# Two transformer layers with attention, pooling, convolution branches and routed experts

A Trainium2 kernel in raw Bass, and a series of changes to it. Each change is traced through the code, then its result is given.

A loop over two layers runs one hand-synchronised block per engine, and a `multi_engine_barrier` at the end of each layer clears the semaphores from `cleared_from` to `cleared_to`. The tensor engine computes projections, scores and transposes into three rotating PSUM pairs of `accf`, and the `plan` list with `freed_by` names the count that frees each pair. The vector engine orders its own dependent steps through `link`, which raises `dve_step` and waits for the running number in `chained[0]`. The branches are merged by gated products and adds, normalised, and routed to 16 experts, two per trip of an 8-trip loop. The gpsimd queue gathers each expert's rows from `x1_scr` and scatter-adds the results into `y_acc`, before a second layer norm.

## The inputs

The reference program's inputs, by name, type and shape:

~~~text
x_prompt: float32 [1, 128, 1024]
x_sample: float32 [1, 512, 1024]
cache_na_k: float32 [1, 2, 128, 8, 64]
cache_na_v: float32 [1, 2, 128, 8, 64]
cache_gqa_k: float32 [1, 2, 128, 2, 64]
cache_gqa_v: float32 [1, 2, 128, 2, 64]
c: float32 [1, 1024]
c_ctx: float32 [1024]
w_ada: float32 [2, 1024, 6144]
b_ada: float32 [2, 6144]
w_in: float32 [2, 1024, 8448]
na_rpb: float32 [2, 8, 15, 31]
qn_g: float32 [2, 64]
kn_g: float32 [2, 64]
conv_w: float32 [2, 3, 512]
conv_b: float32 [2, 512]
pool_w: float32 [2, 4, 128, 128]
pool_scale: float32 [2, 512]
w_branch: float32 [2, 4, 512, 1024]
w_out: float32 [2, 1024, 1024]
ln1_g: float32 [2, 1024]
ln1_b: float32 [2, 1024]
ln2_g: float32 [2, 1024]
ln2_b: float32 [2, 1024]
w_router: float32 [2, 1024, 16]
w_gate: float32 [2, 16, 1024, 1024]
w_up: float32 [2, 16, 1024, 1024]
w_down: float32 [2, 16, 1024, 1024]
~~~

## The kernel

This version passes the check below. Parts that the changes do not touch are left out, as marked.

~~~python
from contextlib import ExitStack
from types import SimpleNamespace
import numpy as np
import concourse.bass as bass
from concourse import mybir
F32 = mybir.dt.float32
BF16 = mybir.dt.bfloat16
U32 = mybir.dt.uint32
ALU = mybir.AluOpType
ACT = mybir.ActivationFunctionType
AX = mybir.AxisListType
P = 128
BANK = 512
D = 1024
DK = D // P
DEPTH = 2
LAT, CTX, PAST = 512, 128, 128
TOK = LAT + CTX
NT = TOK // P
NLT = LAT // P
GW = 64
GR = LAT // GW
HD = 64
NH = 8
KVH = 2
BW = 512
BK = BW // P
WIN_R, WIN_C = 8, 16
NE = 16
FF = 1024
FK = FF // P
CAP_L = 2 * LAT // NE
CAP_C = 2 * CTX // NE
CAP = CAP_L + CAP_C
POOL_WINDOWS = (2, 4, 8, 16)
THETA = 10000.0
EPS = 1e-6
ALPHA = float((2 * DEPTH) ** 0.25)
QSCALE = HD ** -0.5
QC = P // GR
NB = GW // QC
KC = 32
KEY_COL = [min(max(QC * b - WIN_C // 2, 0), GW - KC) for b in range(NB)]
BIAS_W = KC + QC
BIAS_AT = [KEY_COL[b] - QC * b + QC for b in range(NB)]
NWIN = GR * KC
NA_KEYS = NWIN + PAST
MASKED = -(2.0 ** 99)
RING = 4
SLOT = DK * BANK
ADA_SLOTS = 12
MAIN = ["q", "k", "v", "gq", "gkv", "pool", "cc", "ch", "cb"]
SLOTS = [("ada", i) for i in range(ADA_SLOTS)] + [(m, 0) for m in MAIN]
# ... lines 54 to 57 left out
NSEQ = (len(SLOTS) + RING - 1) // RING * RING
PER_EXPERT = 6
EXPERTS_IN_BODY = 2
BODY_SLOTS = PER_EXPERT * EXPERTS_IN_BODY
assert BODY_SLOTS % RING == 0
def slot_of(key):
    s = SLOTS.index(key)
    return s % RING, s // RING
def uses_before_experts(r):
    return len([n for n in range(len(SLOTS)) if n % RING == r])
ATT = [(kind, b, h) for kind in ("na", "gqa") for b in range(NB + 1) for h in range(NH)]
NATT = len(ATT)
NBLK = NATT // NH
NA_UNITS = NATT // 2
def build_program(nc, x_sample, x_prompt, cna_k, cna_v, cg_k, cg_v, cond, small, w_ada, w_main, w_gkv,
# ... lines 73 to 75 left out
    with ExitStack() as ctx:
        def sb(name, shape, dt=F32):
            return ctx.enter_context(nc.sbuf_tensor(name, shape, dt))
        def sem(name):
            return ctx.enter_context(nc.semaphore(name))
# ... lines 81 to 122 left out
            def __init__(self, arena, size):
                self.arena, self.size, self.at = arena, size, 0
            def take(self, *dims):
                n = int(np.prod(dims))
                a = self.arena[:, self.at:self.at + n]
                self.at += n
                assert self.at <= self.size, (self.at, self.size)
                if len(dims) == 2:
                    a = a.rearrange("p (a b) -> p a b", a=dims[0])
                if len(dims) == 3:
                    a = a.rearrange("p (a b c) -> p a b c", a=dims[0], b=dims[1])
                return a
# ... lines 135 to 145 left out
        PW = 8 + LAT + 8 + 8 + CTX + 8
# ... lines 147 to 182 left out
        acc = [ctx.enter_context(nc.psum_tensor(f"acc{i}", [P, 2, BANK], F32)) for i in range(4)]
        accf = [a[:, :, :].rearrange("p a b -> p (a b)") for a in acc]
        o_bank, ot_bank = acc[3][:, 0, :], acc[3][:, 1, :]
        v_scr = nc.dram_tensor("v_scr", [LAT, BW], F32, kind="Internal").ap()
        gate_scr = nc.dram_tensor("gate_scr", [16, P], F32, kind="Internal").ap()
        x1_scr = nc.dram_tensor("x1_scr", [TOK, D], F32, kind="Internal").ap()
        y_acc = nc.dram_tensor("y_acc", [TOK, D], F32, kind="Internal").ap()
        def out_rows(t):
            return y_sample[0, t * P:(t + 1) * P, :] if t < NLT else y_prompt[0, :, :]
        def bc(ap, *dims):
            return bass.AP(ap.tensor, ap.offset, [list(ap.ap[0])] + [list(d) for d in dims])
        consts_in = sem("consts_in")
        x_copied = sem("x_copied")
        const_ready = sem("const_ready")
        gather_done = sem("gather_done")
        scatter_done = sem("scatter_done")
        cleared_from = sem("cleared_from")
        slot_full = [sem(f"slot_full{r}") for r in range(RING)]
        x_in = [sem(f"x_in{i}") for i in range(2)]
        xin_in = [sem(f"xin_in{i}") for i in range(2)]
        x1_out = [sem(f"x1_out{i}") for i in range(2)]
        zin_in = [sem(f"zin_in{i}") for i in range(2)]
        x2_out = [sem(f"x2_out{i}") for i in range(2)]
        names = """cond_in small_in param_in ada_done silu_ready xt_full xt_copied mod_ready h_ready
            gateT_full gateT_copied gate_out gate1_in ln1_in
            q_full q_copied k_full k_copied kcache_in kc_full kc_copied ks_full ks_copied
            v_full v_copied vscr_out vwin_in cachev_in state_out
            g_full g_copied ss_ready std_ready gtok_ready gt_full gt_copied
            gc_dup gc_full gc_copied pool_full pool_ready mix_full mix_copied
            c_full c_copied ch_full u_ready cb_full conv_ready bias_in
            scores_full rowmax_ready probs_ready pt_full pt_copied_act pt_copied_dve
            pv_done o_copied ot_full ot_copied
            logit_full sig_ready proj_full merged_add prod_done
            y_full z_free var_ready std1_ready x1_ready xa_ready x1T_full xmT_ready
            r_full negl_ready el_ready aff_ready affT_full affT_copied topk_ready sel_full sel_ready
            sel_cur xsT_full xsT_ready gate_half gate_full silu_done up_half up_full hdn_ready
            down_half down_full
            yeT_ready ye_full ye_ready ye_free ln2_in var2_ready std2_ready
            x2_ready dve_step dve_loop pool_turn""".split()
        S = {n: sem(n) for n in names}
        cleared_to = sem("cleared_to")
        s = SimpleNamespace(**S)
        plan, freed_by = [], {}
        def unit(key, semaphore, count):
            freed_by[key] = (semaphore, count)
            plan.append(key)
        for t in range(NT):
            unit(("xt", t), s.xt_copied, t + 1)
        unit(("ada",), s.mod_ready, 1)
        unit(("gateT",), s.gateT_copied, 1)
        for f in range(BK):
            unit(("q", f), s.q_copied, 2 * f + 2)
        for f in range(BK):
            unit(("k", f), s.k_copied, f + 1)
        unit(("kc",), s.kc_copied, 1)
        unit(("ks",), s.ks_copied, 1)
        for t in range(NT):
            unit(("v", t), s.v_copied, t + 1)
        for t in range(NT + 1):
            if t < NT:
                unit(("g", t), s.g_copied, 2 * t + 2)
            if t >= 1:
                unit(("gt", t - 1), s.gt_copied, 2 * (t - 1) + 2)
        unit(("gc",), s.gc_copied, 1)
        for f in range(4):
            unit(("pool", f), s.pool_ready, 2 * f + 1)
        for f in range(BK):
            unit(("cc", f), s.c_copied, f + 1)
        for f in range(4):
            unit(("mix", f), s.mix_copied, f + 1)
        for f in range(BK):
            unit(("ch", f), s.u_ready, f + 1)
        for f in range(BK):
            unit(("cb", f), s.conv_ready, f + 1)
        unit(("S", 0), s.probs_ready, 1)
        for a in range(NATT):
            if a + 1 < NATT:
# ... lines 260 to 267 left out
        for t in range(NT + 3):
# ... lines 269 to 274 left out
            if 1 <= t < NT + 1:
                unit(("x1T", t - 1), s.xmT_ready, DK * t)
        unit(("sel",), s.sel_ready, 2)
        at = {key: n for n, key in enumerate(plan)}
        def pair(key):
            return at[key] % 3
        def released(key):
            kind, n = key
            return {"ada": (s.ada_done, n + 1), "q": (s.q_full, BK), "k": (s.k_full, BK), "v": (s.v_full, NT),
                    "gq": (s.g_full, NT), "gkv": (s.g_full, NT), "pool": (s.pool_full, BK),
                    "cc": (s.c_full, BK), "ch": (s.ch_full, BK), "cb": (s.cb_full, BK),
                    "gate": (s.logit_full, 4 * n + 4), "wb": (s.proj_full, 4 * n + 4),
                    "wo": (s.y_full, NT)}[kind]
        part_done = [s.gate_half, s.gate_full, s.up_half, s.up_full, s.down_half, s.down_full]
        def key_tiles(a):
            kind, b, _ = ATT[a]
            return 1 if b == NB else (NA_KEYS if kind == "na" else LAT + PAST) // P
        def value_tile(a, j):
            kind, b, h = ATT[a]
            if kind == "na":
                cols = slice(h * HD, (h + 1) * HD)
                return vctx[:, cols] if b == NB else vwin[:, 2 * b + j, cols] if j < 2 else vcache[:, cols]
            g = h // (NH // KVH)
            tile = NT - 1 if b == NB else j if j < NLT else NT
            return gv[:, tile, g * HD:(g + 1) * HD]
        def bias_of(h, b):
            last = bias[:, h, GR - 1, BIAS_W - 1 - BIAS_AT[b]:BIAS_W - BIAS_AT[b]]
            return bc(last, (-BIAS_W, GR), (-1, KC))
        def group_cols(g):
            return slice(0, LAT) if g == 0 else slice(LAT, TOK)
        with nc.Block() as block:
            @block.sync
            def _(sp):
                sp.dma_start(y_sample[0], x_sample[0]).then_inc(x_copied, 16)
                sp.dma_start(y_prompt[0], x_prompt[0]).then_inc(x_copied, 16)
                sp.dma_start(ident[:], ident_in).then_inc(consts_in, 16)
                sp.dma_start(mask_f, mask_in).then_inc(consts_in, 16)
                sp.dma_start(rope[:], rope_in).then_inc(consts_in, 16)
                sp.dma_start(corr[:], corr_in).then_inc(consts_in, 16)
                sp.wait_ge(x_copied, 32)
            @block.vector
            def _(dve):
                nc.vector.memset(eps[:], EPS).then_inc(const_ready, 1)
                dve.wait_ge(consts_in, 64)
                nc.vector.tensor_copy(ident_b[:], ident[:]).then_inc(const_ready, 1)
                nc.vector.tensor_copy(mask_b[:].rearrange("p a b -> p (a b)"), mask_f).then_inc(const_ready, 1)
                dve.wait_ge(const_ready, 3)
        with nc.Fori(0, DEPTH) as layer:
            with nc.Block() as block:
# ... lines 324 to 359 left out
                    def refill(i, n):
                        e, ahead = n // PER_EXPERT, n + RING
                        sp.wait_ge(part_done[n % PER_EXPERT], i * EXPERTS_IN_BODY + (e + 1))
                        sp.dma_start(ring[:, n % RING, :],
                                     w_exp[layer, i * EXPERTS_IN_BODY + ahead // PER_EXPERT, ahead % PER_EXPERT])\
                            .then_inc(slot_full[n % RING], 16)
# ... lines 366 to 372 left out
                def _(pe):
                    def acquire(key):
                        n = at[key]
                        if n >= 3:
                            pe.wait_ge(*freed_by[plan[n - 3]])
                        return accf[n % 3]
                    def arrived(key):
                        r, use = slot_of(key)
                        pe.wait_ge(slot_full[r], 16 * (use + 1))
                        return ring[:, r, :]
                    def feature_major(key, w, stride, col, n_k, rhs):
                        out = acquire(key)
                        for lo, hi, group in ((0, LAT, 0), (LAT, TOK, 1)):
                            for k in range(n_k):
                                mm = nc.tensor.matmul(out[:, lo:hi], w[:, k * stride + col:k * stride + col + P],
                                                      rhs(k, group), start=(k == 0), stop=(k == n_k - 1))
                        return mm
                    def h_cols(k, g):
                        return hT[:, k, group_cols(g)]
# ... lines 392 to 462 left out
                    mm.then_inc(s.gc_full, 1)
                    for key, full in (("pool", s.pool_full), ("cc", s.c_full)):
                        w = arrived((key, 0))
                        for f in range(BK):
                            feature_major((key, f), w, BANK, f * P, DK, h_cols).then_inc(full, 1)
                    pe.wait_ge(s.param_in, 48)
                    for f in range(4):
                        pe.wait_ge(s.pool_ready, 2 * f + 2)
                        feature_major(("mix", f), poolw[:, f, :], 0, 0, 1,
                                      lambda k, g: br[:, 3, f, group_cols(g)]).then_inc(s.mix_full, 1)
# ... lines 473 to 517 left out
                    def turn_block(j):
                        pe.wait_ge(s.o_copied, j + 1)
                        if j:
                            pe.wait_ge(s.ot_copied, j)
                        for f in range(BK):
                            mm = nc.tensor.transpose(ot_bank[:, f * P:(f + 1) * P], otok[:, j % 2, f * P:(f + 1) * P],
                                                     ident[:])
                        mm.then_inc(s.ot_full, 1)
# ... lines 526 to 538 left out
                    def branch_cols(n):
                        def rhs(k, g):
                            if n == 0 and g == 0:
                                return br[:, 0, k, 0:LAT].rearrange("p (b i r) -> p r b i", b=NB, i=QC)
                            return br[:, n, k, group_cols(g)]
                        return rhs
# ... lines 545 to 547 left out
                    for gi in range(2 * 4):
# ... lines 549 to 551 left out
                        for d in range(4):
                            g = 4 * gi + d
                            feature_major(("L", g), wl, BANK, d * P, DK, h_cols).then_inc(s.logit_full, 1)
                            feature_major(("B", g), wb, BANK, d * P, BK, branch_cols(n)).then_inc(s.proj_full, 1)
                    pe.wait_ge(s.merged_add, 2 * 4 * 4 - 2 * 4)
                    pe.wait_ge(s.prod_done, 4 * DK)
                    wo = [arrived(("wo", j)) for j in range(2)]
# ... lines 559 to 589 left out
                    def part_waits(i, j, part):
                        n = PER_EXPERT * j + part
                        r = n % RING
                        pe.wait_ge(slot_full[r], i * (16 * BODY_SLOTS // RING)
                                   + 16 * (uses_before_experts(r) + n // RING + 1))
                        return ring[:, r, :]
# ... lines 596 to 605 left out
                    def turn_rows(layer_, i, j):
                        pe.wait_ge(gather_done, layer_ * (16 * (NE + 1)) + i * (16 * EXPERTS_IN_BODY) + 16 * (j + 1))
                        for k in range(DK):
                            mm = nc.tensor.transpose(acc[3][:, k // 4, (k % 4) * CAP:(k % 4 + 1) * CAP],
                                                     xs[:, j % 2, k * P:(k + 1) * P], ident[0:CAP, 0:CAP])
                        mm.then_inc(s.xsT_full, 1)
                    pe.wait_ge(s.sel_ready, 2)
                    with pe.Fori(0, NE // EXPERTS_IN_BODY) as i:
                        for j in range(EXPERTS_IN_BODY):
# ... lines 615 to 631 left out
                def _(act):
# ... lines 633 to 717 left out
                    act.wait_ge(s.mix_full, 4)
                    act.wait_ge(s.pool_ready, 8)
                    for r in range(GR):
                        for rr in range(GR):
# ... lines 722 to 725 left out
                    def exps(a):
                        n = key_tiles(a) * P
                        act.wait_ge(s.rowmax_ready, a + 1)
                        if a >= 2:
                            act.wait_ge(s.pt_full, a - 1)
                        nc.scalar.activation(probs[:, a % 2, 0:n], accf[pair(("S", a))][:, 0:n], ACT.Exp,
                                             bias=negmax[:, a:a + 1], accum_out=sums[:, a:a + 1])\
                            .then_inc(s.probs_ready, 1)
                    def block_out(j):
                        kind, b, _ = ATT[j * NH]
                        act.wait_ge(s.ot_full, j + 1)
                        dst = (qT if kind == "na" else gqT)[:, :, b * P:(b + 1) * P]
                        nc.scalar.activation(dst, ot_bank.rearrange("p (f n) -> p f n", f=BK), copy)\
                            .then_inc(s.ot_copied, 1)
# ... lines 740 to 769 left out
                    def load_x(t):
                        if t >= 2:
                            act.wait_ge(s.z_free, t - 1)
                        act.dma_start(xin[:, t % 2, :], out_rows(t)).then_inc(xin_in[t % 2], 16)
# ... lines 774 to 776 left out
                    for t in range(NT + 2):
# ... lines 778 to 792 left out
                        if 1 <= t < NT + 1:
# ... lines 794 to 797 left out
                            for k in range(DK):
                                nc.scalar.activation(xmT[:, (t - 1) % 2, k, :],
                                                     accf[pair(("x1T", t - 1))][:, k * P:(k + 1) * P], ACT.Identity,
                                                     scale=mod[:, g, 32 + k:33 + k], bias=mod[:, g, 24 + k:25 + k])\
                                    .then_inc(s.xmT_ready, 1)
                    act.sem_inc(s.silu_done, 1)
                    act.sem_inc(s.ye_ready, 1)
                    act.wait_ge(s.xa_ready, NT)
                    for n, dst in ((2, lng), (3, lnb)):
# ... lines 807 to 822 left out
                    for t in range(NT):
                        act.wait_ge(s.var2_ready, t + 1)
                        nc.scalar.activation(std[:, 1, t:t + 1], mv[:, 1, t, 1:2], ACT.Sqrt, bias=eps[:, 0:1])\
                            .then_inc(s.std2_ready, 1)
                        act.wait_ge(s.x2_ready, t + 1)
                        act.dma_start(out_rows(t), x1[:, t % 2, :]).then_inc(x2_out[t % 2], 16)
                        if t + 2 < NT:
# ... lines 830 to 833 left out
                def _(dve):
                    v = nc.vector
                    chained = [0]
                    def link(ins):
                        chained[0] += 1
                        ins.then_inc(s.dve_step, 1)
                        dve.wait_ge(s.dve_step, chained[0])
                    dve.wait_ge(s.small_in, 16)
                    dve.wait_ge(s.ada_done, ADA_SLOTS)
# ... lines 843 to 847 left out
                    sc = bc(mod[:, 0, 8:16], (48, 2), (24, 2), (1, 8))
                    v.tensor_scalar(sc, sc, 1.0, None, ALU.add).then_inc(s.dve_step, 1)
                    chained[0] += 1
                    v.tensor_copy(gate_cols.rearrange("p (k g) -> p k g", g=2),
                                  mod[:, :, 16:24].rearrange("p g k -> p k g")).then_inc(s.mod_ready, 1)
                    dve.wait_ge(s.dve_step, chained[0])
                    dve.wait_ge(s.xt_copied, NT)
                    for k in range(DK):
                        for g in range(2):
                            x = hT[:, k, group_cols(g)]
                            v.tensor_scalar(x, x, mod[:, g, 8 + k:9 + k], mod[:, g, k:k + 1], ALU.mult, ALU.add)\
                                .then_inc(s.h_ready, 1)
                    def duplicate(dst, src):
                        return v.tensor_copy(dst.rearrange("p (g c n) -> p g c n", g=KVH, c=2),
                                             bc(src, (HD, KVH), (0, 2), (1, HD)))
                    dve.wait_ge(s.param_in, 48)
                    for t in range(NT):
                        x = gtok[:, t % 2, 0:640]
                        dve.wait_ge(s.g_copied, 2 * t + 2)
                        link(v.tensor_tensor(t1, x, x, ALU.mult))
                        v.tensor_reduce(qk_ss[:, t, :], t1.rearrange("p (h d) -> p h d", d=HD), AX.X, ALU.add)\
                            .then_inc(s.ss_ready, 1)
                        dve.wait_ge(s.std_ready, t + 1)
                        link(v.reciprocal(qk_rstd[:, t, :], qk_std[:, t, :]))
                        xh = x.rearrange("p (h d) -> p h d", d=HD)
                        link(v.tensor_tensor(xh, xh, bc(qk_rstd[:, t, :], (1, 10), (0, HD)), ALU.mult))
                        link(v.tensor_tensor(xh[:, 0:NH, :], xh[:, 0:NH, :], bc(gain[:, 0, :], (0, NH), (1, HD)), ALU.mult))
                        link(v.tensor_tensor(xh[:, NH:10, :], xh[:, NH:10, :], bc(gain[:, 1, :], (0, KVH), (1, HD)), ALU.mult))
                        if t < NLT:
                            link(v.tensor_tensor(t1.rearrange("p (h d) -> p h d", d=HD), xh,
                                                 bc(rope[:, t, 0, :], (0, 10), (1, HD)), ALU.mult))
                            link(v.tensor_tensor(t2.rearrange("p (h d) -> p h d", d=HD), xh,
                                                 bc(rope[:, t, 1, :], (0, 10), (1, HD)), ALU.mult))
                            x4, c4, s4 = (z.rearrange("p (h q n) -> p h q n", h=20, q=2) for z in (x, t1, t2))
                            link(v.tensor_tensor(x4[:, :, 0, :], c4[:, :, 0, :], s4[:, :, 1, :], ALU.subtract))
                            link(v.tensor_tensor(x4[:, :, 1, :], s4[:, :, 0, :], c4[:, :, 1, :], ALU.add))
                        if t >= 2:
                            dve.wait_ge(s.gt_full, t - 1)
                        duplicate(kdup[:, t % 2, :], x[:, BW:BW + P]).then_inc(s.gtok_ready, 1)
                    dve.wait_ge(s.kcache_in, 32)
                    dve.wait_ge(s.gt_full, NT - 1)
                    duplicate(kdup[:, NT % 2, :], g_cached).then_inc(s.gc_dup, 1)
                    dve.wait_ge(s.xt_full, NT)
                    dve.wait_ge(s.vscr_out, 16)
                    for i in range(3):
                        link(v.memset(pu[i], 0.0))
                    for f, win in enumerate(POOL_WINDOWS):
                        dve.wait_ge(s.pool_full, f + 1)
                        if f:
                            dve.wait_ge(s.pool_ready, 2 * f)
                        a = accf[pair(("pool", f))]
                        u, wa, wb = pu[0], pu[1], pu[2]
                        link(v.tensor_copy(u[:, 8:8 + LAT], a[:, 0:LAT]))
                        v.tensor_copy(u[:, 24 + LAT:24 + TOK], a[:, LAT:TOK]).then_inc(s.pool_ready, 1)
                        dve.wait_ge(s.pool_ready, 2 * f + 1)
                        link(v.tensor_tensor(wa[:, 1:PW], u[:, 0:PW - 1], u[:, 1:PW], ALU.add))
                        cur, other, step, lo = wa, wb, 1, 1
                        while 2 * step < win:
                            lo += step
                            link(v.tensor_tensor(other[:, lo:PW - lo + 1], cur[:, lo - step:PW - lo + 1 - step],
                                                 cur[:, lo + step:PW - lo + 1 + step], ALU.add))
                            cur, other, step = other, cur, 2 * step
                        for at0, n in ((8, LAT), (24 + LAT, CTX)):
                            e = bc(cur[:, at0:at0 + 1], (n - 8, 2), (1, 8))
                            link(v.tensor_tensor(e, e, corr[:, f, :].rearrange("p (a b) -> p a b", a=2), ALU.mult))
                        for at0, n, o in ((8, LAT, 0), (24 + LAT, CTX, LAT)):
                            ins = v.scalar_tensor_tensor(out=br[:, 3, f, o:o + n], in0=cur[:, at0:at0 + n],
                                                         scalar=1.0 / win, in1=u[:, at0:at0 + n],
                                                         op0=ALU.mult, op1=ALU.subtract)
                            if o == 0:
                                link(ins)
                        ins.then_inc(s.pool_ready, 1)
                    for f in range(BK):
                        dve.wait_ge(s.c_copied, f + 1)
                        dve.wait_ge(s.ch_full, f + 1)
                        v.tensor_tensor(br[:, 2, f, :], accf[pair(("ch", f))][:, 0:TOK], br[:, 2, f, :], ALU.mult)\
                            .then_inc(s.u_ready, 1)
                    dve.wait_ge(s.state_out, 64)
                    for f in range(BK):
                        dve.wait_ge(s.u_ready, f + 1)
                        if f:
                            dve.wait_ge(s.conv_ready, f)
                        u = br[:, 2, f, :]
                        tap = [smallp[:, 48 + 3 * f + j:49 + 3 * f + j] for j in range(3)]
                        link(v.tensor_scalar(conv_y, u, tap[1], smallp[:, 60 + f:61 + f], ALU.mult, ALU.add))
                        for lo, hi in ((0, LAT), (LAT, TOK)):
                            link(v.scalar_tensor_tensor(out=conv_y[:, lo + 1:hi], in0=u[:, lo:hi - 1], scalar=tap[0],
                                                        in1=conv_y[:, lo + 1:hi], op0=ALU.mult, op1=ALU.add))
# ... lines 936 to 945 left out
                        if kind == "na" and b < NB:
                            if a == 0:
                                dve.wait_ge(s.bias_in, 16 * GR * GR)
                            win = out[:, 0:NWIN].rearrange("p (r c) -> p r c", c=KC)
                            link(v.tensor_tensor(win, win, bias_of(h, b), ALU.add))
                        link(v.reduce_max(rowmax[:, a:a + 1], out[:, 0:n], AX.X))
                        v.tensor_scalar(negmax[:, a:a + 1], rowmax[:, a:a + 1], -1.0, None, ALU.mult)\
                            .then_inc(s.rowmax_ready, 1)
                    def block_norm(j):
                        dve.wait_ge(s.pv_done, NH * (j + 1))
                        link(v.reciprocal(rsum[:, NH * j:NH * (j + 1)], sums[:, NH * j:NH * (j + 1)]))
                        if j >= 2:
                            dve.wait_ge(s.ot_full, j - 1)
                        v.tensor_tensor(otok[:, j % 2, :].rearrange("p (h d) -> p h d", d=HD),
                                        o_bank.rearrange("p (h d) -> p h d", d=HD),
                                        bc(rsum[:, NH * j:NH * (j + 1)], (1, NH), (0, HD)), ALU.mult)\
                            .then_inc(s.o_copied, 1)
                    maxima(0)
                    for a in range(NATT):
                        if a + 1 < NATT:
                            maxima(a + 1)
                        if a >= NA_UNITS:
                            n = key_tiles(a) * P
                            dve.wait_ge(s.pt_full, a + 1)
                            dve.wait_ge(s.pv_done, a - 1)
                            v.tensor_copy(pT[:, a % 2, 0:n], accf[pair(("T", a))][:, 0:n]).then_inc(s.pt_copied_dve, 1)
                        if a % NH == NH - 1:
                            block_norm(a // NH)
                    dve.wait_ge(s.ot_full, NBLK)
                    added = 0
                    for g in range(4 * DK):
                        n, d = (g // 4) % 4, 4 * (g // 16) + g % 4
                        a = accf[pair(("B", g))][:, 0:TOK]
                        dve.wait_ge(s.sig_ready, g + 1)
                        dve.wait_ge(s.proj_full, g + 1)
                        if n == 0:
                            v.tensor_tensor(merged[:, d, :], a, sg[:, g % 2, :], ALU.mult).then_inc(s.prod_done, 1)
                            continue
                        if added:
                            dve.wait_ge(s.merged_add, added)
                        added += 1
                        v.tensor_tensor(prod[:, g % 2, :], a, sg[:, g % 2, :], ALU.mult).then_inc(s.prod_done, 1)
                        dve.wait_ge(s.prod_done, g + 1)
                        v.tensor_tensor(merged[:, d, :], merged[:, d, :], prod[:, g % 2, :], ALU.add)\
                            .then_inc(s.merged_add, 1)
                    def layer_norm(n, t, z, out, var_ready, std_ready, got):
                        for j in range(2):
                            link(v.bn_stats(stats[:, n, t, 6 * j:6 * j + 6], z[:, j * BANK:(j + 1) * BANK]))
                        v.bn_aggr(mv[:, n, t, :], stats[:, n, t, :]).then_inc(var_ready, 1)
                        dve.wait_ge(std_ready, t + 1)
                        link(v.reciprocal(rstd[:, n, t:t + 1], std[:, n, t:t + 1]))
                        link(v.tensor_scalar(z, z, mv[:, n, t, 0:1], rstd[:, n, t:t + 1], ALU.subtract, ALU.mult))
                        link(v.tensor_tensor(z, z, lng, ALU.mult))
                        v.tensor_tensor(out, z, lnb, ALU.add).then_inc(got, 1)
                    dve.wait_ge(s.ln1_in, 32)
                    dve.wait_ge(s.gate1_in, 32)
                    for t in range(NT + 3):
                        if t < NT:
                            g = 0 if t < NLT else 1
                            z = zt[:, t % 2, :]
                            dve.wait_ge(s.y_full, t + 1)
                            link(v.tensor_tensor(z, accf[pair(("y", t))], gate1[:, g, :], ALU.mult))
                            dve.wait_ge(xin_in[t % 2], 16 * (t // 2 + 1))
                            v.scalar_tensor_tensor(out=z, in0=xin[:, t % 2, :], scalar=ALPHA, in1=z,
                                                   op0=ALU.mult, op1=ALU.add).then_inc(s.z_free, 1)
                            dve.wait_ge(s.z_free, t + 1)
                            if t >= 2:
                                dve.wait_ge(s.x1T_full, t - 1)
                                dve.wait_ge(x1_out[t % 2], 32 * (t // 2))
                            layer_norm(0, t, z, x1[:, t % 2, :], s.var_ready, s.std1_ready, s.x1_ready)
                            dve.wait_ge(s.x1_ready, t + 1)
                            v.tensor_scalar(xa[:, t % 2, :], x1[:, t % 2, :], ALPHA, None, ALU.mult)\
                                .then_inc(s.xa_ready, 1)
                        if 2 <= t < NT + 2:
                            q = t - 2
                            a = accf[pair(("r", q))][:, 0:NE]
                            dve.wait_ge(s.r_full, q + 1)
                            link(v.reduce_max(lg[:, q, 0:1], a, AX.X))
                            v.tensor_scalar(lg[:, q, 1:2], lg[:, q, 0:1], -1.0, None, ALU.mult).then_inc(s.negl_ready, 1)
                            dve.wait_ge(s.el_ready, q + 1)
                            link(v.reciprocal(lg[:, q, 3:4], lg[:, q, 2:3]))
                            v.tensor_scalar(aff[:, q, :], lg[:, q, 4:4 + NE], lg[:, q, 3:4], None, ALU.mult)\
                                .then_inc(s.aff_ready, 1)
                        if t >= 3:
                            q = t - 3
                            dve.wait_ge(s.affT_full, q + 1)
                            v.tensor_copy(affT[:, q * P:(q + 1) * P], accf[pair(("affT", q))][0:NE, 0:P])\
                                .then_inc(s.affT_copied, 1)
                    dve.wait_ge(s.affT_copied, NT)
                    for g, cap, first in ((0, CAP_L, 0), (1, CAP_C, CAP_L)):
                        row = affT[:, group_cols(g)]
                        for r in range(cap // 8):
                            v8 = vals[:, first + 8 * r:first + 8 * r + 8]
                            link(v.max(v8, row))
                            link(v.max_index(idx_u[:, first + 8 * r:first + 8 * r + 8], v8, row))
                            link(v.match_replace(row, v8, row, -1.0))
                    link(v.tensor_copy(idx_f[:, 0:CAP_L], idx_u[:, 0:CAP_L]))
                    v.tensor_scalar(idx_f[:, CAP_L:CAP], idx_u[:, CAP_L:CAP], float(LAT), None, ALU.add)\
                        .then_inc(s.topk_ready, 1)
                    dve.wait_ge(s.sel_full, 1)
                    a = accf[pair(("sel",))]
                    link(v.tensor_copy(idx_t[:, NE:NE + 1], a[0:CAP, 0:1]))
                    link(v.tensor_copy(g_t[:, NE:NE + 1], a[0:CAP, NE:NE + 1]))
                    v.tensor_copy(idx_t[:, 0:NE], a[0:CAP, 0:NE]).then_inc(s.sel_ready, 1)
                    v.tensor_copy(g_t[:, 0:NE], a[0:CAP, NE:2 * NE]).then_inc(s.sel_ready, 1)
                    dve.wait_ge(s.sel_ready, 2)
                    dve.sem_inc(s.hdn_ready, 1)
                    dve.sem_inc(s.yeT_ready, 1)
                    def choose(e, j, first):
                        v.tensor_copy(idx_cur[:, j:j + 1], idx_t[:, bass.ds(e, 1)]).then_inc(first, 1)
                        v.tensor_copy(g_cur[:, j:j + 1], g_t[:, bass.ds(e, 1)]).then_inc(s.sel_cur, 1)
                    def per_group(out, ps, vec0, op, bank_step):
                        last = []
                        for g, c0, n in ((0, 0, CAP_L), (1, CAP_L, CAP_C)):
                            last.append(v.tensor_tensor(bc(out[:, c0:c0 + 1], (4 * CAP, 2), (CAP, 4), (1, n)),
                                                        bc(ps[:, c0:c0 + 1], (bank_step, 2), (CAP, 4), (1, n)),
                                                        bc(mod[:, g, vec0:vec0 + 1], (4, 2), (1, 4), (0, n)), op))
                        return last
                    choose(0, 0, s.dve_step)
                    chained[0] += 1
                    with dve.Fori(0, NE // EXPERTS_IN_BODY) as i:
                        for j in range(EXPERTS_IN_BODY):
                            e1 = i * EXPERTS_IN_BODY + (j + 1)
                            base = i * (5 * EXPERTS_IN_BODY) + 5 * j
                            dve.wait_ge(s.xsT_full, e1)
                            x = xsT[:, j % 2, :]
                            for ins in per_group(x, accf[3], 32, ALU.mult, BANK):
                                ins.then_inc(s.dve_loop, 1)
                            dve.wait_ge(s.dve_loop, base + 2)
                            a, b = per_group(x, x, 24, ALU.add, 4 * CAP)
                            a.then_inc(s.dve_loop, 1)
                            b.then_inc(s.xsT_ready, 1)
                            dve.wait_ge(s.ye_free, e1 + 1)
                            choose(e1, 1 - j, s.dve_loop)
                            dve.wait_ge(s.up_full, e1)
                            dve.wait_ge(s.silu_done, e1 + 1)
                            v.tensor_tensor(hdn.rearrange("p (a b) -> p a b", a=2), acc[1][:, :, 0:4 * CAP],
                                            act_s.rearrange("p (a b) -> p a b", a=2), ALU.mult).then_inc(s.hdn_ready, 1)
                            dve.wait_ge(s.down_full, e1)
                            a, b = per_group(yeT, accf[2], 40, ALU.mult, BANK)
                            a.then_inc(s.dve_loop, 1)
                            b.then_inc(s.yeT_ready, 1)
                    dve.wait_ge(s.ln2_in, 32)
                    for t in range(NT):
                        dve.wait_ge(zin_in[t % 2], 16 * (t // 2 + 1))
                        if t >= 2:
                            dve.wait_ge(x2_out[t % 2], 16 * (t // 2))
                        layer_norm(1, t, xin[:, t % 2, :], x1[:, t % 2, :], s.var2_ready, s.std2_ready, s.x2_ready)
                @block.gpsimd
                def _(pool):
                    pool.sem_inc(s.ye_free, 2)
                    for p in range(2):
                        pool.wait_ge(x1_out[p], 32 * ((NT + 1 - p) // 2))
                    def gather(j):
                        pool.indirect_dma_start(xs[:, j, :], None, x1_scr,
                                                bass.IndirectOffsetOnAxis(ap=idx_cur[:, j:j + 1], axis=0))\
                            .then_inc(gather_done, 16)
                    pool.wait_ge(s.sel_cur, 1)
                    gather(0)
                    with pool.Fori(0, NE // EXPERTS_IN_BODY) as i:
                        for j in range(EXPERTS_IN_BODY):
                            e1 = i * EXPERTS_IN_BODY + (j + 1)
                            pool.wait_ge(s.sel_cur, e1 + 1)
                            pool.sem_inc(s.pool_turn, 1)
                            gather(1 - j)
                            pool.wait_ge(s.ye_ready, e1 + 1)
                            pool.sem_inc(s.pool_turn, 1)
                            pool.indirect_dma_start(y_acc, bass.IndirectOffsetOnAxis(ap=idx_cur[:, j:j + 1], axis=0),
                                                    ye[:, j, :], None, compute_op=ALU.add).then_inc(scatter_done, 16)
                            pool.wait_ge(scatter_done, layer * (16 * NE) + i * (16 * EXPERTS_IN_BODY) + 16 * (j + 1))
                            pool.sem_inc(s.ye_free, 1)
                    pool.wait_ge(gather_done, layer * (16 * (NE + 1)) + 16 * (NE + 1))
            nc.multi_engine_barrier(nc.engines, sems_to_clear=range(cleared_from.num, cleared_to.num + 1))
def layout(inputs):
    a = {k: np.asarray(v) for k, v in inputs.items()}
    def blocks(w, n_k, width):
        lead = w.shape[:-2]
        w = w.reshape(*lead, n_k, P, w.shape[-1] // width, width)
        w = np.moveaxis(w, -2, -4)
        w = np.swapaxes(w, -3, -2)
        return np.ascontiguousarray(w).reshape(*lead, w.shape[-4], P, n_k * width)
    def columns(v):
        return np.swapaxes(v.reshape(*v.shape[:-1], -1, P), -1, -2)
    L = DEPTH
    w_in = a["w_in"]
    offs = np.cumsum([0, 512, 512, 512, 512, 128, 128, 512, 512, 512, 512])
    col = {n: w_in[:, :, offs[i]:offs[i + 1]] for i, n in
           enumerate(["q", "k", "v", "gq", "gk", "gv", "cb", "cc", "ch", "pool"])}
    gates = w_in[:, :, offs[-1]:].reshape(L, D, 4, 2, BANK).transpose(0, 3, 2, 1, 4)
    out = {
        "x_sample": a["x_sample"], "x_prompt": a["x_prompt"],
        "cna_k": a["cache_na_k"].reshape(L, PAST, BW), "cna_v": a["cache_na_v"].reshape(L, PAST, BW),
        "cg_k": a["cache_gqa_k"].reshape(L, PAST, P), "cg_v": a["cache_gqa_v"].reshape(L, PAST, P),
        "cond": np.stack([columns(a["c"][0]), columns(a["c_ctx"])], axis=-1),
        "small": np.concatenate([columns(a["b_ada"]),
                                 columns(a["conv_w"]).transpose(0, 2, 3, 1).reshape(L, P, 12),
                                 columns(a["conv_b"]), columns(a["pool_scale"])], axis=-1),
        "w_ada": blocks(a["w_ada"], DK, BANK),
        "w_main": np.stack([blocks(col[n], DK, BANK)[:, 0] for n in MAIN if n != "gkv"], axis=1),
        "w_gkv": blocks(np.concatenate([col["gk"], col["gv"]], axis=-1), DK, 2 * P)[:, 0],
        "w_gate_in": blocks(gates, DK, BANK).reshape(L, 8, P, SLOT),
        "w_branch": blocks(a["w_branch"], BK, BANK).transpose(0, 2, 1, 3, 4).reshape(L, 8, P, BK * BANK),
        "w_out": blocks(a["w_out"], DK, BANK),
        "bias_rows": np.pad(a["na_rpb"], ((0, 0), (0, 0), (0, 0), (QC, QC)))[:, :, ::-1, ::-1],
        "pool_w": a["pool_w"].transpose(0, 2, 1, 3),
# ... lines 1151 to 1183 left out
OUTS = {"y_prompt": (1, CTX, D), "y_sample": (1, LAT, D), "st_na_k": (DEPTH, CTX, BW),
        "st_na_v": (DEPTH, CTX, BW), "st_g_k": (DEPTH, CTX, P), "st_g_v": (DEPTH, CTX, P)}
def kernel(**inputs):
# ... lines 1187 to 1190 left out
    args = {n: nc.dram_tensor(n, a.shape, F32, kind="ExternalInput").ap() for n, a in arrays.items()}
    for n, shape in OUTS.items():
        args[n] = nc.dram_tensor(n, shape, F32, kind="ExternalOutput").ap()
# ... lines 1194 to 1199 left out
~~~

## The check

Each version is built for the chip and then run in the instruction-level simulator with its race detector on. The run must end, and the outputs must be finite and agree with the reference within bounds. A version can fail by a data race (a PSUM bank conflict among them), a semaphore race, a deadlock, NaN or inf, wrong values, a read of memory that it has not written, or a refusal by the build. The simulator fills memory that was never written with NaN and refuses most reads of bytes that still belong to an earlier tile.

## Change 1, to the kernel above

~~~diff
--- before.py
+++ after.py
@@ -981,9 +981,6 @@
                         if n == 0:
                             v.tensor_tensor(merged[:, d, :], a, sg[:, g % 2, :], ALU.mult).then_inc(s.prod_done, 1)
                             continue
-                        if added:
-                            dve.wait_ge(s.merged_add, added)
-                        added += 1
                         v.tensor_tensor(prod[:, g % 2, :], a, sg[:, g % 2, :], ALU.mult).then_inc(s.prod_done, 1)
                         dve.wait_ge(s.prod_done, g + 1)
                         v.tensor_tensor(merged[:, d, :], merged[:, d, :], prod[:, g % 2, :], ALU.add)\
~~~

The change removes the vector engine's wait on `merged_add`, and its `added` counter, before each product written to `prod` in the merge loop. Two things are to be checked: whether each add into `merged[:, d, :]` has landed before a later branch's add reads the same columns, and whether `prod[:, g % 2, :]` is rewritten only after the add that reads its earlier contents has finished.

In the merge loop `g` runs from 0 to 31 and each iteration raises `prod_done` once, on its product. So `dve.wait_ge(s.prod_done, g + 1)` is passed only when product `g` has completed. The add behind it reads `merged[:, d, :]`, last written in iteration `g - 4`, by the product where `n` is 1 and by an add where `n` is 2 or 3. The Trainium skill's page "PSUM — Partial Sum Buffer" gives VectorE a strict FIFO queue. That write stands ahead of product `g`, so it has landed.

Product `g` overwrites slot `g % 2`, last read by add `g - 2` where iteration `g - 2` has `n` above 0; for `g` = 4 and 5 the layer has no earlier reader. Where iteration `g - 1` has `n` above 0, its wait for `g` covers product `g - 1`, which stands behind that add. Iterations 16 to 19 have `n` equal to 0 and do not wait on `prod_done`. For `g` = 20 the last reader of slot 0 is add 14, covered by iteration 15's wait for 16. For `g` = 21 it is add 15, covered by iteration 20's wait for 21. The 24 adds still raise `merged_add`, so the tensor engine's threshold of 24 keeps its meaning.

Verdict: it passes the check.

Result: the version passed the check.

## Change 2, to the kernel above

This one passes the check and is taken as given; a later change starts from it.

~~~diff
--- before.py
+++ after.py
@@ -218,7 +218,7 @@
             sel_cur xsT_full xsT_ready gate_half gate_full silu_done up_half up_full hdn_ready
             down_half down_full
             yeT_ready ye_full ye_ready ye_free ln2_in var2_ready std2_ready
-            x2_ready dve_step dve_loop pool_turn""".split()
+            x2_ready dve_step dve_loop""".split()
         S = {n: sem(n) for n in names}
         cleared_to = sem("cleared_to")
         s = SimpleNamespace(**S)
@@ -1106,10 +1106,10 @@
                         for j in range(EXPERTS_IN_BODY):
                             e1 = i * EXPERTS_IN_BODY + (j + 1)
                             pool.wait_ge(s.sel_cur, e1 + 1)
-                            pool.sem_inc(s.pool_turn, 1)
+                            pool.wait_ge(s.sel_ready, 2)
                             gather(1 - j)
                             pool.wait_ge(s.ye_ready, e1 + 1)
-                            pool.sem_inc(s.pool_turn, 1)
+                            pool.wait_ge(s.sel_ready, 2)
                             pool.indirect_dma_start(y_acc, bass.IndirectOffsetOnAxis(ap=idx_cur[:, j:j + 1], axis=0),
                                                     ye[:, j, :], None, compute_op=ALU.add).then_inc(scatter_done, 16)
                             pool.wait_ge(scatter_done, layer * (16 * NE) + i * (16 * EXPERTS_IN_BODY) + 16 * (j + 1))
~~~

## Change 3, on top of change 2

~~~diff
--- before.py
+++ after.py
@@ -1062,7 +1062,6 @@
                                                         bc(mod[:, g, vec0:vec0 + 1], (4, 2), (1, 4), (0, n)), op))
                         return last
                     choose(0, 0, s.dve_step)
-                    chained[0] += 1
                     with dve.Fori(0, NE // EXPERTS_IN_BODY) as i:
                         for j in range(EXPERTS_IN_BODY):
                             e1 = i * EXPERTS_IN_BODY + (j + 1)
~~~

The change drops the `chained[0]` increment that follows `choose(0, 0, s.dve_step)`, while the copy in `choose` still increments `dve_step`. Two things are to be checked: whether `gather(0)` is ordered behind the copy into `idx_cur` by its wait on `sel_cur`, and whether every `link` in the second `layer_norm` waits for a `dve_step` value that only its own instruction's completion can supply.

`choose(0, 0, s.dve_step)` issues two vector copies: the one into `idx_cur[:, 0:1]` raises `dve_step`, and the one into `g_cur` behind it raises `sel_cur`. The gpsimd queue waits for `sel_cur` to reach 1 before `gather(0)`. The vector queue is strict FIFO, so the index copy is complete by then, and this place holds.

`link` adds one to `chained[0]`, attaches one increment and waits for that number. Call the common value before `choose` C. Its copy takes the semaphore to C+1 while `chained[0]` stays at C. The expert loop counts on `dve_loop`, so the lead of one reaches `layer_norm(1, 0, ...)`. There the first `bn_stats` link waits for C+1, which is already present. The second waits for C+2, which the first `bn_stats` supplies by completing. `v.bn_aggr` then reads all of `stats[:, 1, 0, :]` with nothing ordering it behind the second write, columns 6 to 11. The Trainium skill's page "VectorE: DVE Perf Modes" states that the DRAIN does not make a same-engine read-after-write safe, so this is a data race on `stats`.

Verdict: it fails with a data race.

Result: the version failed with a data race.

~~~text
RaceCondition: Single-core race (core 0)
READ(stats) without proper synchronization with prior op WRITE(stats) which is DVE instruction #706, but this READ is only synchronized with DVE instructions through #705.
Prior Instruction I-6448 : DVE BNStats wait:S[dve_step]>=287 out=[dt.float32@stats_set+66:[[120, 128], [1, 6]]] in=[dt.float32@br_set+6656:[[10240, 128], [1, 512]]]  update:S[dve_step]++1
Current Instruction I-6450 : DVE BNStatsAggregate wait:S[dve_step]>=288 out=[dt.float32@mv_set+10:[[20, 128], [1, 2]]] in=[dt.float32@stats_set+60:[[120, 128], [1, 12]]]  update:S[var2_ready]++1
~~~

## Change 4, to the kernel above

~~~diff
--- before.py
+++ after.py
@@ -893,8 +893,6 @@
                         link(v.memset(pu[i], 0.0))
                     for f, win in enumerate(POOL_WINDOWS):
                         dve.wait_ge(s.pool_full, f + 1)
-                        if f:
-                            dve.wait_ge(s.pool_ready, 2 * f)
                         a = accf[pair(("pool", f))]
                         u, wa, wb = pu[0], pu[1], pu[2]
                         link(v.tensor_copy(u[:, 8:8 + LAT], a[:, 0:LAT]))
~~~

The change removes the wait on `pool_ready` for `2 * f` that the vector engine made before starting each pooling window after the first. Two things are to be checked: whether the previous window's last `scalar_tensor_tensor` has finished reading `u` and `cur` before they are overwritten, and whether each remaining `pool_ready` threshold can be reached only by the instruction it stands for.

Each window ends with two `scalar_tensor_tensor` instructions. The first reads `u` and `cur` at columns 8 to 519 and is passed through `link`, so it has completed. The last reads columns 536 to 663 and only raises `pool_ready`. The next window's first copy writes `u[:, 8:8 + LAT]`, columns 8 to 519, which the last instruction does not touch. That copy goes through `link`, and it stands behind the last `scalar_tensor_tensor` in a queue that the Trainium skill's page "PSUM — Partial Sum Buffer" calls strict FIFO. Passing its `dve_step` wait therefore means that those reads are over. The copy into columns 536 to 663 and every write of `wa` or `wb` come after that wait.

A window raises `pool_ready` twice, on its second copy and on its last `scalar_tensor_tensor`. All windows before `f` supply exactly `2 * f`. The vector wait for `2 * f + 1` therefore needs this window's second copy, which is also the count that frees the PSUM pair. The tensor engine's `2 * f + 2` needs this window's last instruction, and the activation engine's 8 needs the fourth window's. No threshold can be met early.

Verdict: it passes the check.

Result: the version passed the check.
